# Second feed-forward stage: opening preparation moved into unit hooks, and accumulate-DMA splits for the first pair

A Trainium2 kernel in Tile, reviewed for correctness before it was run.

## The reference

~~~python
import jax, jax.numpy as jnp
from jax import lax
import numpy as np
D_MODEL = 1024
BATCH = 1
SEQ = 512
DEPTH = 1
CHUNK = 64
D_PLE = 256
D_FF = 2816
D_CONV = 512
CONV_WIDTH = 31
N_HEADS_GLA = 4
D_GLA_K = 256
D_GLA_V = 512
HEAD_K = D_GLA_K // N_HEADS_GLA
HEAD_V = D_GLA_V // N_HEADS_GLA
GATE_RANK = 16
GATE_TAU = 16.0
D_MIX = D_CONV + D_GLA_V
D_IN = 2 * D_CONV + 2 * D_GLA_K + 2 * D_GLA_V + GATE_RANK
EPS = 1e-6
SPLIT_POINTS = (
    D_CONV,
    2 * D_CONV,
    2 * D_CONV + D_GLA_K,
    2 * D_CONV + 2 * D_GLA_K,
    2 * D_CONV + 2 * D_GLA_K + D_GLA_V,
    2 * D_CONV + 2 * D_GLA_K + 2 * D_GLA_V,
)
kernel_name = "hymba_conformer_gla_macaron_block"
def _rmsnorm(x, g):
    xf = x.astype(jnp.float32)
    y = xf * lax.rsqrt(jnp.mean(xf * xf, axis=-1, keepdims=True) + EPS)
    return (y * g.astype(jnp.float32)).astype(x.dtype)
def _layernorm(x, g, b):
    xf = x.astype(jnp.float32)
    mu = jnp.mean(xf, axis=-1, keepdims=True)
    var = jnp.mean(jnp.square(xf - mu), axis=-1, keepdims=True)
    y = (xf - mu) * lax.rsqrt(var + EPS)
    return (y * g.astype(jnp.float32) + b.astype(jnp.float32)).astype(x.dtype)
def _swiglu(x, w_in, w_out):
    gate, up = jnp.split(x @ w_in, 2, axis=-1)
    return (jax.nn.silu(gate) * up) @ w_out
def _conv_module(a, b, w_dw, b_dw, ln_g, ln_b):
    glu = a * jax.nn.sigmoid(b)
    y = lax.conv_general_dilated(
        glu, w_dw[:, None, :],
        window_strides=(1,),
        padding=((CONV_WIDTH - 1, 0),),
        dimension_numbers=("NWC", "WIO", "NWC"),
        feature_group_count=D_CONV,
    ) + b_dw
    return jax.nn.silu(_layernorm(y, ln_g, ln_b))
def _to_chunks(t, n_heads):
    bsz, seq, width = t.shape
    return t.reshape(bsz, seq // CHUNK, CHUNK, n_heads, width // n_heads).transpose(0, 1, 3, 2, 4)
def _gla(q, k, v, r, g_lr, w_gate_up, b_gate, o_norm):
    bsz, seq, _ = q.shape
    f32 = jnp.float32
    log_a = jax.nn.log_sigmoid((g_lr @ w_gate_up + b_gate).astype(f32)) / GATE_TAU
    qc = _to_chunks(q.astype(f32), N_HEADS_GLA) * (HEAD_K ** -0.5)
    kc = _to_chunks(k.astype(f32), N_HEADS_GLA)
    vc = _to_chunks(v.astype(f32), N_HEADS_GLA)
    cum = jnp.cumsum(_to_chunks(log_a, N_HEADS_GLA), axis=3)
    e_pos = jnp.exp(cum)
    e_neg = jnp.exp(-cum)
    q_dec = qc * e_pos
    a_low = jnp.einsum("bnhtd,bnhsd->bnhts", q_dec, kc * e_neg)
    a_up = jnp.einsum("bnhtd,bnhsd->bnhts", qc * e_neg, kc * e_pos)
    pos = jnp.arange(CHUNK)
    scores = jnp.where(pos[:, None] >= pos[None, :], a_low, a_up)
    o_intra = jnp.einsum("bnhts,bnhsv->bnhtv", scores, vc)
    cum_end = cum[:, :, :, -1:, :]
    kv = jnp.einsum("bnhsd,bnhsv->bnhdv", kc * jnp.exp(cum_end - cum), vc)
    decay = jnp.exp(cum_end[:, :, :, 0, :])
    def step(state, inp):
        dec, kv_c = inp
        return dec[..., None] * state + kv_c, state
    s0 = jnp.zeros((bsz, N_HEADS_GLA, HEAD_K, HEAD_V), f32)
    _, s_prev = lax.scan(step, s0, (jnp.moveaxis(decay, 1, 0), jnp.moveaxis(kv, 1, 0)))
    s_prev = jnp.moveaxis(s_prev, 0, 1)
    o_inter = jnp.einsum("bnhtd,bnhdv->bnhtv", q_dec, s_prev)
    o = (o_intra + o_inter).transpose(0, 1, 3, 2, 4).reshape(bsz, seq, N_HEADS_GLA, HEAD_V)
    o = o * lax.rsqrt(jnp.mean(o * o, axis=-1, keepdims=True) + EPS)
    o = o * o_norm.astype(f32).reshape(N_HEADS_GLA, HEAD_V)
    return (o.reshape(bsz, seq, D_GLA_V) * jax.nn.silu(r.astype(f32))).astype(q.dtype)
def setup_inputs(seed: int = 0) -> dict:
    key = jax.random.key(seed)
    ks = jax.random.split(key, 24)
    f32 = jnp.float32
    def w(k, shape, fan_in):
        return jax.random.normal(k, shape, f32) * (fan_in ** -0.5)
    def gain(k, shape):
        return 1.0 + 0.05 * jax.random.normal(k, shape, f32)
    def bias(k, shape, scale=0.02):
        return scale * jax.random.normal(k, shape, f32)
    return {
        "x": jax.random.normal(ks[0], (BATCH, SEQ, D_MODEL), f32),
        "p": jax.random.normal(ks[1], (DEPTH, BATCH, SEQ, D_PLE), f32),
        "ffn1_norm": gain(ks[2], (DEPTH, D_MODEL)),
        "ffn1_w_in": w(ks[3], (DEPTH, D_MODEL, 2 * D_FF), D_MODEL),
        "ffn1_w_out": w(ks[4], (DEPTH, D_FF, D_MODEL), D_FF),
        "mix_norm": gain(ks[5], (DEPTH, D_MODEL)),
        "w_in": w(ks[6], (DEPTH, D_MODEL, D_IN), D_MODEL),
        "conv_w": w(ks[7], (DEPTH, CONV_WIDTH, D_CONV), CONV_WIDTH),
        "conv_b": bias(ks[8], (DEPTH, D_CONV)),
        "conv_ln_g": gain(ks[9], (DEPTH, D_CONV)),
        "conv_ln_b": bias(ks[10], (DEPTH, D_CONV)),
        "gate_w_up": w(ks[11], (DEPTH, GATE_RANK, D_GLA_K), GATE_RANK),
        "gate_b": bias(ks[12], (DEPTH, D_GLA_K), 0.1),
        "gla_norm": gain(ks[13], (DEPTH, D_GLA_V)),
        "w_out": w(ks[14], (DEPTH, D_MIX, D_MODEL), D_MIX),
        "ffn2_norm": gain(ks[15], (DEPTH, D_MODEL)),
        "ffn2_w_in": w(ks[16], (DEPTH, D_MODEL, 2 * D_FF), D_MODEL),
        "ffn2_w_out": w(ks[17], (DEPTH, D_FF, D_MODEL), D_FF),
        "ple_norm": gain(ks[18], (DEPTH, D_MODEL)),
        "ple_w_gate": w(ks[19], (DEPTH, D_MODEL, D_MODEL), D_MODEL),
        "ple_w_proj": w(ks[20], (DEPTH, D_PLE, D_MODEL), D_PLE),
        "final_norm": gain(ks[21], (D_MODEL,)),
    }
def reference(x, p, ffn1_norm, ffn1_w_in, ffn1_w_out, mix_norm, w_in, conv_w, conv_b,
              conv_ln_g, conv_ln_b, gate_w_up, gate_b, gla_norm, w_out, ffn2_norm,
              ffn2_w_in, ffn2_w_out, ple_norm, ple_w_gate, ple_w_proj, final_norm):
    h = x
    for i in range(DEPTH):
        h = h + 0.5 * _swiglu(_rmsnorm(h, ffn1_norm[i]), ffn1_w_in[i], ffn1_w_out[i])
        z = _rmsnorm(h, mix_norm[i]) @ w_in[i]
        conv_a, conv_gt, q, k, v, r, g_lr = jnp.split(z, SPLIT_POINTS, axis=-1)
        y_conv = _conv_module(conv_a, conv_gt, conv_w[i], conv_b[i], conv_ln_g[i], conv_ln_b[i])
        y_gla = _gla(q, k, v, r, g_lr, gate_w_up[i], gate_b[i], gla_norm[i])
        h = h + jnp.concatenate([y_conv, y_gla], axis=-1) @ w_out[i]
        h = h + 0.5 * _swiglu(_rmsnorm(h, ffn2_norm[i]), ffn2_w_in[i], ffn2_w_out[i])
        gate = jax.nn.sigmoid(_rmsnorm(h, ple_norm[i]) @ ple_w_gate[i])
        h = h + gate * (p[i] @ ple_w_proj[i])
    return _rmsnorm(h, final_norm)
_drawn_inputs = setup_inputs
def setup_inputs(seed=0):
    import zlib
    import numpy as np
    out = dict(_drawn_inputs(seed))
    spreads = {}
    factors = {'conv_b': 4.328,
     'conv_ln_g': 2.813,
     'conv_ln_b': 7.918,
     'gate_b': 4.252,
     'gla_norm': 3.4,
     'ffn2_norm': 3.552,
     'ple_norm': 7.471}
    for name, (base, spread) in spreads.items():
        noise = np.random.default_rng([zlib.crc32(name.encode()), seed]).standard_normal(out[name].shape)
        drawn = base * np.exp(spread * noise) if base else spread * noise
        out[name] = __import__('jax').numpy.asarray(drawn.astype(out[name].dtype))
    for name, factor in factors.items():
        out[name] = (out[name] * factor).astype(out[name].dtype)
    return out
~~~

## The kernel before

This version passed the check below.

Parts that the change does not touch are left out, as marked.

~~~python
from contextlib import ExitStack
import concourse.bass as bass
import concourse.tile as tile
from concourse import mybir
from concourse.masks import make_identity
from concourse._compat import with_exitstack
F32 = mybir.dt.float32
F32R = mybir.dt.float32r
I32 = mybir.dt.int32
AF = mybir.ActivationFunctionType
ALU = mybir.AluOpType
PSUM = bass.MemoryType.PSUM
P = 128
SEQ = 512
D = 1024
DC = D // P
DFF = 2816
D_CONV = 512
WIDTH = 31
PAD = WIDTH - 1
HK = 64
HV = 128
CH = 64
NCH = SEQ // CH
TB = SEQ // P
RANK = 16
D_PLE = 256
EPS = 1e-6
HALF = SEQ // 2
CUTS = ((0, 4), (4, 8), (8, 12), (12, 16), (16, 22))
class Ordered:
    def __init__(self, tc, engine):
        self.tc, self.engine, self.on, self.last, self.latest = tc, engine, False, None, None
    def __getattr__(self, name):
        call = getattr(self.engine, name)
        def run(*args, **kwargs):
            inst = call(*args, **kwargs)
            if self.on:
                if self.last is not None:
                    self.behind(inst, self.last)
                self.last = inst
# ... lines 42 to 44 left out
    def behind(self, inst, first):
        self.tc.add_manual_dep(inst.ins, first.ins.name,
# ... lines 47 to 49 left out
def block_kernel(ctx: ExitStack, tc: tile.TileContext, a: dict, out: bass.AP):
# ... lines 51 to 55 left out
    cp = ctx.enter_context(tc.tile_pool(name="const", bufs=1))
    big = ctx.enter_context(tc.tile_pool(name="big", bufs=1))
    wp = ctx.enter_context(tc.tile_pool(name="w", bufs=1))
    tp = ctx.enter_context(tc.tile_pool(name="tmp", bufs=2))
# ... lines 60 to 65 left out
    NA = 20
    NCV = 4
    other = {}
    whole_of = {}
    def bt2(dt=F32R, s="a"):
        t = big.tile([P, 2, SEQ], dt, tag="A", bufs=NA, name=nm(s))
# ... lines 72 to 74 left out
    def bt(dt=F32, s="a"):
        if dt not in other:
            t, other[dt] = bt2(dt, s)
            return t
        return other.pop(dt)
    def cvt(dt=F32, s="cv"):
        return big.tile([P, SEQ], dt, tag="CV", bufs=NCV, name=nm(s))
    def tmp(s, w=SEQ, dt=F32, bufs=2):
        return tp.tile([P, w], dt, tag=s, bufs=bufs, name=nm(s))
# ... lines 84 to 86 left out
    def region(*names):
        for level, name in enumerate(names):
            if len(stack) <= level or stack[level][0] != name:
                close_to(level)
                es = ExitStack()
                stack.append((name, es, es.enter_context(tc.tile_pool(name=nm("p" + name), bufs=1, space=PSUM))))
        return stack[len(names) - 1][2]
    def psum(pool_, n, shape, tag="mm"):
        return pool_.tile(shape, F32, tag=tag, bufs=n, name=nm("pd" if len(shape) == 3 else "ps"))
# ... lines 96 to 121 left out
    ident = cp.tile([P, P], F32, name="ident")
    make_identity(nc, ident)
    ones = cp.tile([P, 1], F32, name="ones")
    pool.memset(ones, 1.0)
    negh = cp.tile([P, 16], F32, name="negh")
# ... lines 127 to 130 left out
    col0 = cp.tile([P, DC], F32, name="colx")
    nc.scalar.dma_start(out=col0, in_=a["columns"][:, 0:DC])
    col = cp.tile([P, ncol + 4 * WIDTH - DC], F32, name="col")
# ... lines 134 to 141 left out
    warm = cp.tile([P, 1], F32, name="warm")
# ... lines 143 to 145 left out
    for _ in range(9):
        pe.matmul(idle[:, 0:P], zeros, zeros, start=True, stop=True)
    def split(src, s, alloc=bt):
        hi, lo = bt2(s=s) if alloc is bt else (alloc(F32R, s + "H"), alloc(F32R, s + "L"))
        h_, l_ = hi, lo
# ... lines 151 to 165 left out
    def raw(nk, ncol):
        return wp.tile([P, 1024], F32, tag="raw", bufs=6, name=nm("wr"))[:, :nk * ncol].rearrange(
# ... lines 168 to 174 left out
    def high(r3):
        nk, nc_ = r3.shape[1], r3.shape[2]
        hi = wp.tile([P, 1024], F32R, tag="wh", bufs=6, name=nm("wh"))
        lo = wp.tile([P, 1024], F32R, tag="wl", bufs=6, name=nm("wl"))
# ... lines 179 to 217 left out
    def rsqrt_mean(ss, n, w, bufs=3, between=None):
# ... lines 219 to 221 left out
        pool.tensor_tensor(out=rs, in0=ms, in1=negh[:, :w], op=ALU.pow)
        if between is not None:
            between()
        return rs
    def spread(col, copy=True):
        ps = aux()
        for j in range(TB):
            pe.transpose(ps[:, j * P:(j + 1) * P], col[:, j:j + 1].to_broadcast([P, P]), ident)
        if not copy:
            return ps
        bc = tmp("bc", bufs=1)
# ... lines 233 to 291 left out
    T_KEYS = {"t2": (1, 1), "t3": (0, 1), "t1": (0, 0), "t4": (1, 0)}
    class Right:
# ... lines 294 to 315 left out
        def sums2(self, jp, last=True):
            t1, b12 = self.raw[0, 0, jp], self.raw[0, 1, jp]
            b21, b22 = self.raw[1, 0, jp], self.raw[1, 1, jp]
            sub(b12, b22, b12)
            sub(b22, b22, t1)
            if not last:
                return lambda: sub(b21, b21, b22)
            sub(b21, b21, b22)
        def split(self, *names):
            for name in names:
                op = self.op[name] = []
# ... lines 327 to 349 left out
    class Left:
        def __init__(self, w, f):
            self.w, self.f, self.done, self.cut = w, f, {}, {}
        def fetch(self, *names):
            for name in names:
                if not hasattr(self, name):
                    c0 = self.f * P + (DFF if name[1] == "2" else 0)
                    setattr(self, name, load(self.w, 4 * (name[2] == "2"), 4, c0, 2 * P))
        def sum(self, out, x, y, op=ALU.subtract):
            dve.tensor_tensor(out=out, in0=x, in1=y, op=op)
        def tile(self):
            return wp.tile([P, 1024], F32, tag="sm", bufs=2, name=nm("sm")).rearrange("p (k c) -> p k c", k=4)
        def part(self, name, engine=None):
            if name not in self.done:
                self.done[name] = low(self.cut.pop(name, None) or high(getattr(self, name)), engine or dve)
            return self.done[name]
        def cast(self, *names):
            for name in names:
                self.cut[name] = high(getattr(self, name))
        def add_part(self, *names):
            for name in names:
                self.done[name] = added(self.cut.pop(name, None) or high(getattr(self, name)))[:2]
        def s12(self):
            if hasattr(self, "s1"):
                return
            self.sum_first()
# ... lines 376 to 378 left out
        def load_s1(self):
            self.s1, c0 = self.whole(), (self.f * P + DFF) // (2 * P)
            nc.sync.dma_start(out=self.s1, in_=self.w[c0, :, 0:4])
            pool.dma_start(out=self.s1, in_=self.w[c0, :, 4:8], accum_op=ALU.add)
        def minus(self, name, of):
            to = getattr(self, of) if of == "a21" else self.whole()
# ... lines 385 to 388 left out
        def sum_first(self):
            self.s1, self.s2 = self.tile(), self.tile()
            self.sum(self.s1, self.a21, self.a22, ALU.add)
        def sum_second(self):
            self.sum(self.s2, self.s1, self.a11)
        def s3_(self):
            if hasattr(self, "s3"):
# ... lines 396 to 398 left out
        def s4_(self):
            if hasattr(self, "s4"):
                return
            self.s4 = self.a12
            self.sum(self.s4, self.a12, self.s2)
    ffn1_in = a["ffn1_w_in"]
    hT = [big.tile([P, SEQ], F32, tag="H", bufs=DC, name=nm("h")) for _ in range(DC)]
# ... lines 406 to 414 left out
    def split_w(k, n, copy=act.copy, cols=1):
        if k % 2 == 0:
            wpart.append([wp.tile([P, 1024], F32R, tag=t, bufs=6, name=nm(t)).rearrange("p (k c) -> p k c", k=2)
# ... lines 418 to 434 left out
    for c in (4, 6):
        load_x(c)
        load_x(c + 1)
        load_w(c, 2)
    w1 = Left(ffn1_in, 2)
    w1.fetch("a11", "a21")
    x_rows = []
    gwu = cp.tile([P, 2 * P], F32, name="gwu")
    def more_loads():
        sp.on = True
        w1.fetch("a22", "a12")
        for t in range(TB):
            x_rows.append(whole_of[id(bt2(F32, "xr")[0])][1].rearrange("p k c -> p (k c)"))
# ... lines 448 to 454 left out
    for c in range(DC):
# ... lines 456 to 464 left out
        if c == 4:
            more_loads()
    xb = Right(hg, "ffn1_norm")
    steps = xb.steps()
    ssx = tmp("ssx", 16, bufs=1)[:, :TB]
    def squared_rows(t):
        act.activation(tmp("sq", 2 * SEQ), x_rows[t], AF.Square, accum_out=ssx[:, t:t + 1])
    w2 = Left(ffn1_in, 4)
    w2.fetch("a11", "a12")
    steps[0]()
    xb.sums1(0)
    w1.part("a11")
    xb.pieces(1, 0)
    xb.sums2(0)
    w1.sum_first()
    xb.pieces(0, 1)
    xb.pieces(1, 1)
    xb.sums1(1)
    w1.cast("a12")
    squared_rows(0)
    xb.sums2(1)
    w1.sum_second()
    w1.part("a12")
    squared_rows(1)
    squared_rows(2)
    squared_rows(3)
    mid = [rsqrt_mean(ssx, D, TB)]
    xb.split("t2")
    w1.part("s2")
    w2.cast("a11")
    w2.add_part("a12")
    w2.fetch("a21", "a22")
    w2.load_s1()
    made = []
    def constants():
        mean = cp.tile([P, P], F32R, name="mean")
        pool.memset(mean.bitcast(F32), 1.0 / D_CONV)
        m1, m2 = (bt(s="m1")[:, 0:4 * CH].rearrange("p (c t) -> p c t", t=CH) for _ in range(2))
        mask = cp.tile([P, 4, CH], I32, name="mask")
        pool.memset(m1, 1.0)
        pool.memset(m2, 1.0)
        pool.affine_select(out=m1, in_=m1, compare_op=ALU.is_gt, fill=0.0, base=0,
                           pattern=[[0, 4], [-1, CH]], channel_multiplier=1)
        pool.affine_select(out=m2, in_=m2, compare_op=ALU.is_gt, fill=0.0, base=-CH,
                           pattern=[[0, 4], [-1, CH]], channel_multiplier=1)
        pool.tensor_copy(mask[0:CH], m1[0:CH])
        pool.tensor_copy(mask[CH:P], m2[CH:P])
        nbias = cp.tile([P, 2], F32, name="nbias")
        for j in range(2):
            dve.tensor_scalar(nbias[:, j:j + 1], vec("gate_b", j), -1.0, None, ALU.mult)
        made[:] = mean, mask, nbias
    AHEAD = 4
# ... lines 517 to 534 left out
    def ffn(w_in, w_out, x, gname, given, first, rsb, hooks, start, far={}, casts={}, adds=(), sums={}):
# ... lines 536 to 546 left out
        def times_row(src, i, name):
            o = tmp(name)
            dve.tensor_tensor(out=two(o), in0=two(src), in1=row(i), op=ALU.mult)
            return o
        def silu(g):
            s = tmp("s")
            act.activation(s, g, AF.Silu)
# ... lines 554 to 570 left out
        def gated_block(p, s, u, i):
            if not hasattr(p, "m"):
                p.m = tmp("m", 2 * SEQ, bufs=1).rearrange("p (f c) -> p f c", f=2)
            dve.tensor_tensor(out=p.m[:, i], in0=u, in1=s, op=ALU.mult)
        def snap(ps, name, rest=None):
            if name == "sq":
                o = rest if rest is not None else two(tmp(name, 2 * SEQ))
                if len(ps.shape) == 2 and rest is None:
                    act.copy(o[:, 0], ps)
                else:
                    act.copy(o, ps)
                return o
            o = tmp(name, bufs=1)
            act.copy(o, ps)
            return o
        def gated(p, s, u, i):
            if not hasattr(p, "m"):
                p.m = tmp("m", 2 * SEQ, bufs=1).rearrange("p (f c) -> p f c", f=2)
            dve.tensor_tensor(out=p.m[:, :, i * HALF:(i + 1) * HALF], in0=two(u), in1=two(s), op=ALU.mult)
        def act_parts(p, adding=False):
            c = [c for c, (f0, f1) in enumerate(CUTS) if f0 <= p.f < f1][0]
            to = cvt if c % 2 == 0 and p.f == CUTS[c][0] else bt
            if not adding:
                p.acts = [split(p.m[:, f, :], "act", to) for f in range(2)]
                return
            p.acts = []
            for f in range(2):
                hi, lo = bt2(s="act") if to is bt else (to(F32R, "actH"), to(F32R, "actL"))
                p.acts.append(added((hi, lo, p.m[:, f, :]))[:2])
                act.copy(hi, p.m[:, f, :])
        def m1(p):
            mode[0] = 2 if p.wide else 1
            if p.wide and p.odd and p is pairs[end]:
                p.y = doubles()
            p.x = (doubles if p.odd else double)() if p.wide else (bank if p.f else fixed)()
            mul2(p.x, p.part("a11"), x.op["b11"], True, False)
            p.a = p.both = snap(p.x, "sq")
            if not p.wide:
                p.a = p.both[:, 0]
        def m2(p):
            if not (p.wide and p.odd and p is pairs[end]):
                p.y = doubles() if p.wide else (fixed if p is pairs[start + 1] else bank)()
            mul2(p.y, p.part("a12"), x.op["b21"], True, True)
            def gate0():
                p.s0 = silu(plus(p.y, p.a, 0, "g1"))
            if p is pairs[start]:
                after["m5", start] = [lambda: p.cast("s4"), lambda: act_parts(pairs[0], True) if start else None, gate0]
                return []
            if p.wide:
                held = []
                after["m7", p.f // 2] = [lambda: held.append(plus(p.y, p.a, 0, "g1"))]
                def gate1():
                    p.s0 = silu(held[0])
                after["m5", p.f // 2] = [gate1]
                return []
            if p is pairs[start + 1]:
                after["m6", p.f // 2] = [lambda: held.append(plus(p.y, p.a, 0, "g1"))]
                after["m6+", p.f // 2] = lambda: setattr(p, "s0", silu(held[0]))
                held = []
                return []
            return [gate0]
        def m6(p):
            mul2(p.x, p.part("s2"), x.op["t2"], False, False, True)
            p.u2 = snap(p.x, "sq" if p.wide else "u2")
        def m7(p):
            p.w = doubles() if p.wide and not p.odd else double()
            mul2(p.w, p.part("s3"), x.op["t3"], True, False)
        def m5(p):
            mul2(p.x, p.part("s1"), x.op["t1"], False, False, True)
            p.u = plus(p.w, snap(p.x, "sq", None if p.wide else p.both[:, 1]), 1, "u1")
        def m4(p):
            mul2(p.w, p.part("a22"), x.op["t4"], False, True)
            gated(p, p.s0, plus(p.w, p.u2, 0, "u1"), 0)
        def m3(p):
            mul2(p.x, p.part("s4"), x.op["b22"], False, True, True)
            if p.wide:
                o = tmp("g1")
                act.copy(two(o), p.x[:, :, 0:HALF])
                dve.tensor_tensor(out=two(o), in0=p.x[:, :, HALF:], in1=two(o), op=ALU.add)
                dve.tensor_tensor(out=two(o), in0=two(o), in1=row(1), op=ALU.mult)
                if p is not pairs[end]:
                    after["m6", p.f // 2 + 1] = [lambda: act_parts(p)]
                def gate1():
                    p.s1 = silu(o)
                return [gate1, lambda: gated(p, p.s1, p.u, 1)] + ([lambda: act_parts(p)] if p is pairs[end] else [])
            elif p is pairs[start]:
                o = times_row(p.x, 1, "g1")
                after["m6", p.f // 2 + 1] = (after.pop(("m6", p.f // 2 + 1), [])
                                             + [lambda: gated(p, silu(o), p.u, 1), lambda: act_parts(p)]
                                             + [after.pop(("m6+", p.f // 2 + 1), lambda: None)])
                return []
            else:
                s = silu(times_row(p.x, 1, "g1"))
            if p is pairs[end]:
                return [lambda: gated(p, s, p.u, 1), lambda: act_parts(p)]
            after["m6", p.f // 2 + 1] = [lambda: act_parts(p)]
            return [lambda: gated(p, s, p.u, 1)]
        USES = {"m1": ("a11", m1), "m2": ("a12", m2), "m6": ("s2", m6), "m7": ("s3", m7), "m5": ("s1", m5),
                "m4": ("a22", m4), "m3": ("s4", m3)}
        def unit(kind, i):
            p = pairs[i]
            def go(run):
                left = run(p)
                for f in after.pop((kind, i), ()):
                    f()
                hooks.get((kind, i), lambda *_: None)()
                return left
            part, run = USES[kind]
            before = []
            if kind in ("m1", "m2"):
                before.append((7, lambda: p.fetch(part)))
            elif kind == "m6":
                before += [(9, lambda: p.fetch("a21", "a22")), (sums.get((kind, i), 6), p.s12)]
            elif kind in ("m7", "m3"):
                before.append((sums.get((kind, i), 6), p.s3_ if kind == "m7" else p.s4_))
            if (kind, i) in casts:
                before.append((casts[kind, i], lambda: p.cast(part)))
            make = p.add_part if (kind, i) in adds else p.part
            before.append((far.get((kind, i), AHEAD + (kind == "m5")), lambda: make(part)))
            return before, lambda: go(run)
        def second(cut):
            f0, f1 = cut
            last = f1 == CUTS[-1][1]
            kn = f1 - f0
            nk = kn // 2 if last else kn
            ps = {}
            def piece(n, g, begin, final, key=None):
                def get():
                    got[f0, n, g] = load(w_out, f0 + g * nk, nk, n * P, 2 * P)
                def make():
                    got[f0, n, g] = parts(got[f0, n, g])
                def run():
                    left = []
                    wh, wl = got.pop((f0, n, g))
                    if begin and last and n in (2, 4):
                        ps[n], ps[n + 1] = parted((double if n == 4 and pairs[end].odd else doubles)())
                    elif begin:
                        ps[n], ps[n + 1] = fixed(), fixed()
                    def products(i):
                        cs = slice(i * P, (i + 1) * P)
                        for kk in range(nk):
                            k = g * nk + kk
                            f = f0 + k
                            mm3(ps[n + i], wh[:, kk, cs], wl[:, kk, cs], *pairs[f // 2].acts[f % 2],
                                k == 0, k == kn - 1)
                    def add_to(i):
                        h = hT[n + i]
                        dve.scalar_tensor_tensor(out=h, in0=ps[n + i], scalar=0.5, in1=h,
                                                 op0=ALU.mult, op1=ALU.add)
                        if last:
                            hi, lo = bt2(s="hg")
                            act.activation(hi, h, AF.Copy, scale=vec(gname, n + i))
                            left.append((h, hi, lo, vec(gname, n + i)))
                    for i in range(2):
                        products(i)
                        if final and not (last and n in (2, 4)):
                            add_to(i)
                    if final and last and n in (2, 4):
                        add_to(0)
                        add_to(1)
                    if key:
                        hooks.get(key, lambda *_: None)()
                    if not left:
                        return []
                    def lower():
                        for h, hi, lo, g in left:
                            dve.scalar_tensor_tensor(out=lo, in0=h, scalar=g, in1=hi.bitcast(F32),
                                                     op0=ALU.mult, op1=ALU.subtract)
                            nhg.append((hi, lo))
# ... lines 740 to 745 left out
                return [(7, get), (AHEAD, make)], run
            if not last:
                return [piece(n, 0, True, True, ("g2", f0) if n == 0 else None) for n in range(0, DC, 2)]
            return ([piece(n, 0, True, False, ("last", n)) for n in range(0, 6, 2)],
# ... lines 750 to 752 left out
        def add(kind, i):
            if 0 <= i < npair and (kind, i) not in had:
                had.add((kind, i))
                units.append(unit(kind, i))
        cut_of = {f1 // 2 - 1: (f0, f1) for f0, f1 in CUTS}
        due = []
        for unit_ in (("m1", start), ("m2", start), ("m1", start + 1)):
            add(*unit_)
        for i in range(start, npair):
            add("m1", i)
            add("m2", i)
            add("m6", i)
            add("m7", i)
# ... lines 766 to 769 left out
            elif i == start:
                add("m2", i + 1)
            units += due[:1]
            if i == start:
                add("m2", i + 1)
            add("m4", i)
            add("m3", i)
# ... lines 777 to 782 left out
        def first_out(norm_of_rows):
            got["rsb"] = norm_of_rows
            hooks.get(("first", 0), lambda *_: None)()
            if not start:
                return
            g, u = zip(*((scaled(first[i][0], "g1"), scaled(first[i][1], "u1")) for i in range(2)))
            s = [silu(v) for v in g]
            for i in range(2):
                gated_block(p0, s[i], u[i], i)
        opening = ("m2", 1) if start else ("m7", 0)
        more = hooks.get(opening, lambda *_: None)
        hooks[opening] = lambda *_: (more(), first_out(rsb()))
        drive(units)
        mode[0], turn_no[0] = 0, 0
# ... lines 797 to 799 left out
    def sums_hooks(x, names, at):
        h = {}
        for name, key in zip(names, at):
            h[key] = lambda *_, name=name: x.split(name)
        return h
    hooks = sums_hooks(xb, ("t3", "t1", "t4"), (("m1", 1), ("m1", 2), ("m6", 1)))
    hooks.update({("first", 0): lambda *_: w1.cast("a22"),
                  ("m6", 1): lambda *_: (w2.minus("s2", "a11"), w2.add_to("s2", "s1"),
                                         w2.minus("s3", "a21"), w2.add_to("s3", "a11"), xb.split("t4"))})
    hooks.update({("m3", 3): lambda *_: constants(),
                  ("m4", 10): lambda *_: w_ahead.append(ahead(w_in, D_CONV, 2 * P)),
                  ("last", 4): lambda *_: w_ahead.append(ahead(w_in, 0, 2 * P))})
    FAR = {("m5", 1): 3, ("m3", 1): (2, 9), ("m6", 2): 3, ("m7", 2): 3, ("m3", 2): (2, 9), ("m5", 2): (4, 9), ("m4", 2): (5, 1), ("m1", 3): 3, ("m2", 3): 3}
    SUMS = {("m3", 1): 5, ("m3", 2): 4}
    CASTS = {("m6", 2): 3, ("m7", 2): 3, ("m1", 3): 4}
    ADDS = {("m4", 2), ("m4", 9), ("m2", 10)}
    hg, norm = ffn(ffn1_in, a["ffn1_w_out"], xb, "mix_norm", {0: Left(ffn1_in, 0), 1: w1, 2: w2},
                   (ps0[:2], ps0[2:]), lambda: spread(mid[0]), hooks, 1, FAR, CASTS, ADDS, SUMS)
    pool.on = False
    mean, mask, nbias = made
    C_Q, C_K = 2 * D_CONV, 2 * D_CONV + 256
# ... lines 821 to 838 left out
    APART = (0, 0, 2, 2)
    def conv_steps(c):
        y, g, tap = acc[c], glu[c], cw[:, c * WIDTH:(c + 1) * WIDTH]
        if not APART[c]:
            dve.tensor_scalar(y, g, tap[:, PAD:WIDTH], vec("conv_b", c), ALU.mult, ALU.add)
            yield
# ... lines 845 to 850 left out
    def taps(n):
        for _ in range(n):
            if not conv:
                return
            i = turn[0] % min(2, len(conv))
# ... lines 856 to 979 left out
    def end_decay(j):
# ... lines 981 to 985 left out
        dc = cp.tile([P, NCH], F32, name=nm("decay"))
# ... lines 987 to 1150 left out
    def early_parts():
# ... lines 1152 to 1155 left out
        wh, wl = (wp.tile([P, 1024], F32R, tag="sm", bufs=2, name=nm("sm")).rearrange("p (k c) -> p k c", k=2)
# ... lines 1157 to 1248 left out
    dve.tensor_tensor(out=acc012, in0=acc012, in1=acc[3], op=ALU.add)
    acch, accl = split(acc012, "sum")
    low(wo[3])
    ffn2_in = a["ffn2_w_in"]
    wf = {i: Left(ffn2_in, 2 * i) for i in range(2)}
    w0, w1 = wf[0], wf[1]
    w0.fetch("a11", "a12", "a21", "a22")
    w1.fetch("a11", "a12")
    first_part(4, wo[4])
    mub = aux()
# ... lines 1259 to 1272 left out
    def ln_sums():
        lln.append(rsqrt_mean(colsum([sqs[0]]), D_CONV, TB))
        w0.sum_first()
        w0.sum_second()
    def ln_out():
        rln = spread(lln[0], copy=False)
# ... lines 1279 to 1281 left out
                dve.tensor_tensor(out=t, in0=acc[c], in1=rln, op=ALU.mult)
                for y in (hi, t):
                    act.activation(y, t, AF.Silu, bias=vec("conv_ln_b", c), scale=vec("conv_ln_g", c))
                mix[c] = hi, lo
                yc.append(t)
            if c:
                hi, lo = mix[c - 1]
                dve.tensor_tensor(out=lo, in0=yc[c - 1], in1=hi.bitcast(F32), op=ALU.subtract)
        low(wo[7])
    first_part(3, wo[3], {6: ln_sums})
    first_part(6, wo[6], {5: ln_out})
    norm = Norm()
    nhg, later, squares = [], [], []
    def wout_h(n, ps):
        h = hT[n]
        dve.tensor_tensor(out=h, in0=ps, in1=h, op=ALU.add)
        g, (hi, lo) = vec("ffn2_norm", n), bt2(s="hg")
        act.activation(hi, h, AF.Copy, scale=g)
        sq = norm.acc if n == 0 else bt(s="sq")
        act.activation(sq, h, AF.Square)
        squares.append(sq)
        flush()
        def lower():
            dve.scalar_tensor_tensor(out=lo, in0=h, scalar=g, in1=hi.bitcast(F32), op0=ALU.mult, op1=ALU.subtract)
            nhg.append((hi, lo))
        later.append(lower)
    def flush():
        for f in later:
            f()
        later.clear()
    w0.s3_()
    w0.part("a11")
    w0.part("a12")
    w0.add_part("s2")
    for k in range(4):
        for n in range(3):
            w, ps = half[n]
            wh, wl = rows_of(w, k)
            pe.matmul(ps, wh, mix[k][0], start=False, stop=False)
            pe.matmul(ps, wl, mix[k][0], start=False, stop=False)
        for n in range(3):
            pe.matmul(half[n][1], rows_of(half[n][0], k)[0], mix[k][1], start=False, stop=(k == 3))
    pT, p_raw = [], []
    def load_p():
        for k in range(2):
            p_raw.append(bt(s="p"))
            nc.sync.dma_start(out=p_raw[k], in_=a["pT"][k * P:(k + 1) * P])
    def split_p(k):
        pT.append(split(p_raw[k], "pT"))
    def squares_in(n):
        for _ in range(n):
            dve.tensor_tensor(out=norm.acc, in0=norm.acc, in1=squares.pop(1), op=ALU.add)
    for n in range(7):
        if n > 2:
            part(half[n][1], half[n][0], range(0, 4), False, True)
        wout_h(n, half[n][1])
        if n == 3:
            w0.add_part("s3")
        elif n == 4:
            w1.add_part("a11")
        if n > 3:
            squares_in(2)
    first_part(7, wo[7])
    part(half[7][1], half[7][0], range(0, 4), False, True)
    xb = Right(None, "ffn2_norm")
    xb.pieces(0, 0)
    xb.pieces(0, 1)
    wout_h(7, half[7][1])
    xb.sums1(0)
    xb.sums1(1)
    flush()
    hg = nhg
    xb.take(hg)
    mode[0] = 1
    close_to(1)
    mid = []
    xb.pieces(1, 0)
    b21 = [xb.sums2(0, False)]
    xb.pieces(1, 1)
    b21.append(xb.sums2(1, False))
    xb.split("t2")
    w1.add_part("a12")
    w1.fetch("a21", "a22")
    w1.load_s1()
    xb.split("t3")
    squares_in(1)
    xb.split("t1")
    for f in b21:
        f()
    hooks = {}
    hooks.update({("first", 0): lambda *_: w0.cast("a22"),
                  ("m6", 0): lambda *_: (mid.append(norm.rows()), w1.minus("s2", "a11"), w1.add_to("s2", "s1"),
                                         w1.minus("s3", "a21"), w1.add_to("s3", "a11"), xb.split("t4"))})
    hooks.update({("m7", 9): lambda *_: load_p(), ("m2", 10): lambda *_: split_p(0), ("m6", 10): lambda *_: split_p(1)})
    w_gate = a["ple_w_gate"]
    q11, q21, q12, q22, b11, b21, t2, wproj = ([] for _ in range(8))
    def narrow(tag, bufs, s_):
        return wp.tile([P, 1024], F32, tag=tag, bufs=bufs, name=nm(s_)).rearrange("p (k c) -> p k c", k=2)
    def quarter(to, k, e, tag="raw", bufs=6):
        for jp in range(2):
            to.append(narrow(tag, bufs, "wq"))
            fetch(to[-1], w_gate, 4 * k + 2 * jp, 2, e * SEQ, SEQ)
    praw, s1, n2, gfin = [], [], [], []
    def project_in():
        for e in range(2):
            praw.append([bt(s="pw") for _ in range(2)])
            for k in range(2):
                nc.sync.dma_start(out=praw[e][k], in_=a["ple_w_proj"][0][k * P:(k + 1) * P, e * SEQ:(e + 1) * SEQ])
    def project(e):
        hi, lo = (wp.tile([P, 1024], F32R, tag=t, bufs=6, name=nm(t)).rearrange("p (k c) -> p k c", k=2)
                  for t in ("wh", "wl"))
        for k in range(2):
            act.copy(hi[:, k], praw[e][k])
            dve.tensor_tensor(out=lo[:, k], in0=praw[e][k], in1=hi[:, k].bitcast(F32), op=ALU.subtract)
        wproj.append((hi, lo))
    HS = [slice(h * HALF, (h + 1) * HALF) for h in range(2)]
    def row_sums(jp):
        s1.append(two(bt(s="s1")))
        n2.append(two(bt(s="n2")))
        for jj in range(2):
            c = 2 * jp + jj
            x1, n = s1[jp][:, jj], n2[jp][:, jj]
            act.activation(x1, hT[4 + c][:, HS[1]], AF.Copy, scale=vec("ple_norm", 4 + c))
            for h, op, out_ in ((1, ALU.add, x1), (0, ALU.subtract, n)):
                dve.scalar_tensor_tensor(out=out_, in0=hT[c][:, HS[h]], scalar=vec("ple_norm", c), in1=x1,
                                         op0=ALU.mult, op1=op)
    def q_high(to, src, jp):
        to.append(added(high(src[jp])))
    def first_sum(jp):
        sub(q11[jp], q12[jp], q11[jp])
    def second_sum(jp):
        t2.append(narrow("sm", 2, "sm"))
        sub(t2[jp], q11[jp], q22[jp])
    def third_sum(jp):
        act.mul(q12[jp], q12[jp], -1.0)
        pool.dma_start(out=q12[jp], in_=q22[jp], accum_op=ALU.add)
    def final_in():
        for i in range(2):
            gfin.append(bt(s="gfin"))
            nc.sync.dma_start(out=gfin[i], in_=a["final_norm"][i * SEQ:(i + 1) * SEQ].partition_broadcast(P))
    def todo(*fs):
        return lambda *_: [f(*v) for f, *v in fs]
    hooks.update({("last", 2): todo((act.activation, warm, ones, AF.Sigmoid), (quarter, q11, 0, 0), (quarter, q21, 1, 0, "sm", 2), (quarter, q12, 0, 1)),
                  ("last", 4): todo((q_high, b11, q11, 0), (quarter, q22, 1, 1), (project_in,)),
                  ("rest", 0): todo((q_high, b11, q11, 1)),
                  ("rest", 2): todo((q_high, b21, q21, 0), (first_sum, 0), (third_sum, 0)),
                  ("rest", 4): todo((q_high, b21, q21, 1), (first_sum, 1), (third_sum, 1)),
                  ("rest", 6): todo((final_in,), (row_sums, 0))})
    hg, norm = ffn(ffn2_in, a["ffn2_w_out"], xb, "ple_norm", wf, None, lambda: spread(mid[0]), hooks, 0,
                   {("m5", 0): 3, ("m3", 0): (2, 9), ("m6", 1): 3, ("m7", 1): 3, ("m3", 1): (2, 9), ("m5", 1): (4, 9),
                    ("m4", 1): (5, 1), ("m1", 2): 3, ("m2", 2): 3},
                   {("m6", 1): 3, ("m7", 1): 3, ("m1", 2): 4}, {("m4", 1)}, {("m3", 0): 5, ("m3", 1): 4})
    def of_rows(k, h):
        return [tuple(t[:, HS[h]] for t in hg[4 * k + c]) for c in range(4)]
    a11, a12, a21, a22 = of_rows(0, 0), of_rows(1, 0), of_rows(0, 1), of_rows(1, 1)
    s3 = [None, None]
    def row_diff(jp):
        s3[jp] = two(bt(s="s3"))
        for jj in range(2):
            h = hT[2 * jp + jj]
            dve.tensor_tensor(out=s3[jp][:, jj], in0=h[:, HS[0]], in1=h[:, HS[1]], op=ALU.subtract)
    def row_last(jp):
        for jj in range(2):
            c = 4 + 2 * jp + jj
            dve.scalar_tensor_tensor(out=n2[jp][:, jj], in0=hT[c][:, HS[0]], scalar=vec("ple_norm", c),
                                     in1=n2[jp][:, jj], op0=ALU.mult, op1=ALU.add)
    def split_rows(src, jp):
        hi, lo = (two(t) for t in bt2(s="s"))
        act.copy(hi, src[jp])
        sub(lo, src[jp], hi.bitcast(F32))
# ... lines 1452 to 1490 left out
    def parts_of(t, e, z, pq, pt, c0=0, c1=SEQ, by=act):
        cs = slice(c0, c1)
        first = t not in hf
        if first:
            hn = hf[t] = cvt()
# ... lines 1496 to 1563 left out
    row_sums(1)
    t1, t3 = q11, q12
    n2_ = [x for jp in range(2) for x in split_rows(n2, jp)]
    project(0)
    m1 = [kept(p_, "sq") for p_ in x_]
    times(y_, a12, b21, first=True, last=True)
    b2 = [low(later_high(t)) if t is t2[1] else parts(t) for t in t2]
    pool.on, pool.last = True, None
    b3 = []
    for t in t3:
        b3.append(added(later_high(t)))
        squared = act.latest
    rs = norm.rows()
    i0 = inputs(0, 0)
    z0 = plus(y_[0], m1[0])
    i1 = inputs(1, 0, True)
    z1 = plus(y_[1], m1[1])
    times(x_, n2_, b2)
    row_diff(0)
    row_diff(1)
    s3_ = [x for jp in range(2) for x in split_diff(jp)]
    for jp in range(2):
        pool.dma_start(out=t2[jp], in_=w_gate[0, :, 4 + 2 * jp:6 + 2 * jp], accum_op=ALU.add)
    pool.on = False
    body(0, 0, z0, *i0)
    body(1, 0, z1, *i1)
    squared = act.latest
    b1 = [parts(t1[0])]
    both = tmp("m", 2 * SEQ, bufs=1).rearrange("p (f c) -> p f c", f=2)
    for i in range(2):
        act.copy(both[:, i], x_[i])
    w_ = [fixed(), fixed()]
    times(w_, s3_, b3, first=True)
    s1_ = split_rows(s1, 0)
    row_last(0)
    b1.append(parts(t1[1]))
    s1_ += split_rows(s1, 1)
    row_last(1)
    project(1)
    times(x_, s1_, b1)
    b4 = [low(later_high(t)) for t in t2]
    x5 = [kept(p_, "sq") for p_ in x_]
    squared = act.latest
# ... lines 1607 to 1657 left out
_INS = ["ple_w_proj", "final_norm"]
def layouts(v):
# ... lines 1660 to 1679 left out
    made["gate_up"] = np.tile(v["gate_w_up"][0], (P // RANK, 1))
    made["gate_down"] = np.concatenate([low_rank, np.zeros_like(low_rank)], axis=2)
    return {name: np.ascontiguousarray(t) for name, t in made.items()}
def kernel(**inputs):
# ... lines 1684 to 1688 left out
    for name, v in layouts({name: np.asarray(v) for name, v in inputs.items()}).items():
        arrays[f"in_{name}"] = v
        aps[name] = nc.dram_tensor(f"in_{name}", v.shape, mybir.dt.from_np(v.dtype), kind="ExternalInput").ap()
    out = nc.dram_tensor("out", (1, SEQ, D), F32, kind="ExternalOutput").ap()
# ... lines 1693 to 1697 left out
~~~

## The change

The change shortens the stretch before the first matmuls of the second feed-forward stage. Splitting of the right-hand sums t2, t3 and t1, the last square sum, the low part of `w1`'s a12 and the finishing b21 differences now run from hooks after units m1 and m2 of pair 0, so the tensor engine can start sooner. The low parts of `w0`'s s1 and of pair 0's activations are made with an accumulating DMA, which takes those subtractions off the vector engine.

~~~diff
--- before.py
+++ after.py
@@ -655,9 +655,9 @@
                 return [gate1, lambda: gated(p, p.s1, p.u, 1)] + ([lambda: act_parts(p)] if p is pairs[end] else [])
             elif p is pairs[start]:
                 o = times_row(p.x, 1, "g1")
                 after["m6", p.f // 2 + 1] = (after.pop(("m6", p.f // 2 + 1), [])
-                                             + [lambda: gated(p, silu(o), p.u, 1), lambda: act_parts(p)]
+                                             + [lambda: gated(p, silu(o), p.u, 1), lambda: act_parts(p, not start)]
                                              + [after.pop(("m6+", p.f // 2 + 1), lambda: None)])
                 return []
             else:
                 s = silu(times_row(p.x, 1, "g1"))
@@ -1358,18 +1358,12 @@
     xb.pieces(1, 0)
     b21 = [xb.sums2(0, False)]
     xb.pieces(1, 1)
     b21.append(xb.sums2(1, False))
-    xb.split("t2")
-    w1.add_part("a12")
     w1.fetch("a21", "a22")
     w1.load_s1()
-    xb.split("t3")
-    squares_in(1)
-    xb.split("t1")
-    for f in b21:
-        f()
-    hooks = {}
+    hooks = {("m1", 0): lambda *_: (xb.split("t2"), w0.add_part("s1"), xb.split("t3"), squares_in(1)),
+             ("m2", 0): lambda *_: (xb.split("t1"), w1.add_part("a12"), [f() for f in b21])}
     hooks.update({("first", 0): lambda *_: w0.cast("a22"),
                   ("m6", 0): lambda *_: (mid.append(norm.rows()), w1.minus("s2", "a11"), w1.add_to("s2", "s1"),
                                          w1.minus("s3", "a21"), w1.add_to("s3", "a11"), xb.split("t4"))})
     hooks.update({("m7", 9): lambda *_: load_p(), ("m2", 10): lambda *_: split_p(0), ("m6", 10): lambda *_: split_p(1)})
~~~

## The check

The check is the build for the chip, then a run in the instruction-level simulator with its race detector on. The run must end, and the outputs must be finite and agree with the reference within bounds. The ways it can end:

A. it passes
B. a data race: two accesses to the same memory (SBUF, PSUM or DRAM) that nothing orders, a PSUM bank conflict among them
C. a semaphore race: a wait that different increments can meet, or an increment or clear that is not ordered with a wait and can change what the wait sees
D. deadlock or hang: instructions wait on each other for ever, whether the build finds the cycle, the simulator stops, or the run times out
E. NaN or inf turns up in an output or on the way
F. wrong values: finite, but they differ from the reference by more than the check allows
G. a read of memory that was never written or still holds another tile's data, or an access out of bounds
H. the build refuses the kernel: no space, an operand or instruction that the hardware rules do not allow, or a check of the builder such as low-precision accumulation
I. the chip stops the program with an error

## The review, before the run

**Least trusted place: the deferred b21 sums.** `b21 = [xb.sums2(0, False)]` and `b21.append(xb.sums2(1, False))` collect two closures. Each one performs `sub(b21, b21, b22)` on the raw right-hand tiles. Before the change, `for f in b21: f()` ran them on the spot. Now the hook `("m2", 0): lambda *_: (..., [f() for f in b21])` looks up `b21` when it is called.

Between the lambda and the call stands `q11, q21, q12, q22, b11, b21, t2, wproj = ([] for _ in range(8))`. This rebinds the same local of `block_kernel` to an empty list. The hook fires inside `ffn(ffn2_in, ...)`, in `drive(units)`, which comes after that line. The new list is first filled by `("rest", 2): todo((q_high, b21, q21, 0), ...)`, long after m2 of pair 0. The comprehension therefore iterates over nothing, and no instruction is emitted for either difference.

**What that does to the numbers.**
- `sums2` leaves t3 = b22 − b12 and t2 = b22 − t1. With t1 = b12 − b11 in the usual Winograd scheme, t2 = b22 − b12 + b11.
- t4 must be b21 − t2, stored at `T_KEYS["t4"] = (1, 0)`.
- `xb.split("t4")` in the ("m6", 0) hook now splits plain b21. That tile is written and finite, so nothing reports it.
- Every pair's `m4` does `mul2(p.w, p.part("a22"), x.op["t4"], False, True)`, so the product lacks −a22·t2.
- The result goes through `gated(..., 0)`, which is the up projection for tokens 0–255 in all 22 feature tiles.
- For similar block variances the correct value has variance about 2 units (two K halves) and the missing term about 3. The error exceeds the signal. It passes through 0.5·swiglu into the residual, and `final_norm` cannot hide it.

**Other late-bound names.** `xb`, `w0`, `w1`, `mid` and `squares_in` keep their meaning until `ffn` returns. `norm` is rebound only by the result of `ffn`.

**Hook timing.** m1(0), m2(0) and m1(1) precede m6(0). t2 and t3 are split after m1(0) and t1 after m2(0), so each exists before m6, m7 and m5 read it. The `opening` wrapper for start 0 sits on ("m7", 0), so it replaces neither new hook.

**Squares.** Eight are appended and six are popped in the n = 4..6 trips. The hook pops the last, before `norm.rows()` in the m6(0) hook. This is safe.

**Weight slots.** `wh` and `wl` have 6 buffers. a11, a12, s2 and s3 of `w0` plus a11 of `w1` make five, and s1 is the sixth. `w1`'s a12 is the seventh and takes the slot of `w0`'s a11, whose reader m1(0) is already issued. No cycle is visible. The later `part("s1")` for m5 finds `done` filled.

**Early s1.** `w0.sum_first()` wrote it in `ln_sums`. The tile is read as it stands and is not reused before the DMA reads it, because tile tracking orders that.

**`act_parts(p, not start)`.** For start 0 this selects the adding branch. The allocations are the same four CV tiles as `split` would take. The first stage already runs this branch on pair 0. `m` has one buffer, so the next pair's first `gated` waits for the DMA, which costs time only. The accumulate is issued from the Pool queue, where the Trainium skill's "DMA: Bandwidth & Descriptors" places accumulating and casting DMAs.

**Races and PSUM.** No bank, accumulation flag or hand-written semaphore changes. Dependencies come from tile accesses. The missing subtraction removes a writer and leaves no unordered access.

Chances: A 3%, B 1%, C 0.5%, D 3%, E 0.5%, F 90%, G 1%, H 0.8%, I 0.2%.

Forecast: F.

## The result

The version gave wrong values.

~~~text
output 0 (1, 512, 1024): relative error 5.475e-01 (under 2e-2 is asked for); farthest at (0, 29, 115): -2.606144666671753 for 1.2417808771133423
~~~

## The repair

A later version passed the same check. Against the failing version:

~~~diff
--- before.py
+++ after.py
@@ -535,19 +535,19 @@
     def ffn(w_in, w_out, x, gname, given, first, rsb, hooks, start, far={}, casts={}, adds=(), sums={}):
         norm = Norm()
         nhg, squares = [], []
         got = {}
         npair = DFF // (2 * P)
         after = {}
         end = npair - 1
         pairs = {i: given.get(i) or Left(w_in, 2 * i) for i in range(npair)}
         for i, p in pairs.items():
-            p.wide, p.odd = start + 2 <= i, (i - start) % 2
+            p.wide, p.odd = i > 2, (i - 3) % 2
         def row(i):
             return got['rsb'][:, i * HALF:(i + 1) * HALF].unsqueeze(1).to_broadcast([P, 2, HALF])
         def times_row(src, i, name):
             o = tmp(name)
             dve.tensor_tensor(out=two(o), in0=two(src), in1=row(i), op=ALU.mult)
             return o
         def silu(g):
             s = tmp("s")
             act.activation(s, g, AF.Silu)
@@ -610,31 +610,31 @@
         def m2(p):
             if not (p.wide and p.odd and p is pairs[end]):
                 p.y = doubles() if p.wide else (fixed if p is pairs[start + 1] else bank)()
             mul2(p.y, p.part("a12"), x.op["b21"], True, True)
             def gate0():
                 p.s0 = silu(plus(p.y, p.a, 0, "g1"))
             if p is pairs[start]:
                 after["m5", start] = [lambda: p.cast("s4"), lambda: act_parts(pairs[0], True) if start else None, gate0]
                 return []
+            held = []
+            def gate():
+                held.append(plus(p.y, p.a, 0, "g1"))
+            def gate1():
+                p.s0 = silu(held[0])
             if p.wide:
-                held = []
-                after["m7", p.f // 2] = [lambda: held.append(plus(p.y, p.a, 0, "g1"))]
-                def gate1():
-                    p.s0 = silu(held[0])
-                after["m5", p.f // 2] = [gate1]
+                after["m7", p.f // 2], after["m5", p.f // 2] = [gate], [gate1]
                 return []
-            if p is pairs[start + 1]:
-                after["m6", p.f // 2] = [lambda: held.append(plus(p.y, p.a, 0, "g1"))]
-                after["m6+", p.f // 2] = lambda: setattr(p, "s0", silu(held[0]))
-                held = []
+            if p is not pairs[start + 1]:
+                after["m5", p.f // 2] = [gate, lambda: p.cast("s4"), gate1]
                 return []
-            return [gate0]
+            after["m6", p.f // 2], after["m6+", p.f // 2] = [gate], gate1
+            return []
         def m6(p):
             mul2(p.x, p.part("s2"), x.op["t2"], False, False, True)
             p.u2 = snap(p.x, "sq" if p.wide else "u2")
         def m7(p):
             p.w = doubles() if p.wide and not p.odd else double()
             mul2(p.w, p.part("s3"), x.op["t3"], True, False)
         def m5(p):
             mul2(p.x, p.part("s1"), x.op["t1"], False, False, True)
             p.u = plus(p.w, snap(p.x, "sq", None if p.wide else p.both[:, 1]), 1, "u1")
@@ -647,23 +647,25 @@
                 o = tmp("g1")
                 act.copy(two(o), p.x[:, :, 0:HALF])
                 dve.tensor_tensor(out=two(o), in0=p.x[:, :, HALF:], in1=two(o), op=ALU.add)
                 dve.tensor_tensor(out=two(o), in0=two(o), in1=row(1), op=ALU.mult)
                 if p is not pairs[end]:
                     after["m6", p.f // 2 + 1] = [lambda: act_parts(p)]
                 def gate1():
                     p.s1 = silu(o)
                 return [gate1, lambda: gated(p, p.s1, p.u, 1)] + ([lambda: act_parts(p)] if p is pairs[end] else [])
-            elif p is pairs[start]:
+            elif p.f // 2 < 3 - start:
                 o = times_row(p.x, 1, "g1")
-                after["m6", p.f // 2 + 1] = (after.pop(("m6", p.f // 2 + 1), [])
-                                             + [lambda: gated(p, silu(o), p.u, 1), lambda: act_parts(p, not start)]
-                                             + [after.pop(("m6+", p.f // 2 + 1), lambda: None)])
+                then = [lambda: gated(p, silu(o), p.u, 1)]
+                held = [lambda: act_parts(p), after.pop(("m6+", p.f // 2 + 1), lambda: None)]
+                if p is pairs[0]:
+                    after["m5", 1], held = held, []
+                after["m6", p.f // 2 + 1] = after.pop(("m6", p.f // 2 + 1), []) + then + held
                 return []
             else:
                 s = silu(times_row(p.x, 1, "g1"))
             if p is pairs[end]:
                 return [lambda: gated(p, s, p.u, 1), lambda: act_parts(p)]
             after["m6", p.f // 2 + 1] = [lambda: act_parts(p)]
             return [lambda: gated(p, s, p.u, 1)]
         USES = {"m1": ("a11", m1), "m2": ("a12", m2), "m6": ("s2", m6), "m7": ("s3", m7), "m5": ("s1", m5),
                 "m4": ("a22", m4), "m3": ("s4", m3)}
@@ -763,18 +765,20 @@
             add("m2", i)
             add("m6", i)
             add("m7", i)
             add("m5", i)
             if i == end:
                 half, rest = second(cut_of[i])
                 units.append(half[0])
             elif i == start:
                 add("m2", i + 1)
+            elif i == 1:
+                add("m1", 2)
             units += due[:1]
             if i == start:
                 add("m2", i + 1)
             add("m4", i)
             add("m3", i)
             units += due[1:2]
             due = due[2:]
             if i in cut_of and i < end:
                 due += second(cut_of[i])
@@ -1344,33 +1348,34 @@
     first_part(7, wo[7])
     part(half[7][1], half[7][0], range(0, 4), False, True)
     xb = Right(None, "ffn2_norm")
     xb.pieces(0, 0)
     xb.pieces(0, 1)
     wout_h(7, half[7][1])
     xb.sums1(0)
     xb.sums1(1)
     flush()
+    squares_in(1)
     hg = nhg
     xb.take(hg)
     mode[0] = 1
     close_to(1)
     mid = []
     xb.pieces(1, 0)
-    b21 = [xb.sums2(0, False)]
+    for_t4 = [xb.sums2(0, False)]
     xb.pieces(1, 1)
-    b21.append(xb.sums2(1, False))
+    for_t4.append(xb.sums2(1, False))
     w1.fetch("a21", "a22")
     w1.load_s1()
-    hooks = {("m1", 0): lambda *_: (xb.split("t2"), w0.add_part("s1"), xb.split("t3"), squares_in(1)),
-             ("m2", 0): lambda *_: (xb.split("t1"), w1.add_part("a12"), [f() for f in b21])}
+    hooks = {("m1", 0): lambda *_: (xb.split("t2"), w0.add_part("s1"), xb.split("t3")),
+             ("m1", 1): lambda *_: (mid.append(norm.rows()), xb.split("t1"), [f() for f in for_t4])}
     hooks.update({("first", 0): lambda *_: w0.cast("a22"),
-                  ("m6", 0): lambda *_: (mid.append(norm.rows()), w1.minus("s2", "a11"), w1.add_to("s2", "s1"),
+                  ("m6", 0): lambda *_: (w1.minus("s2", "a11"), w1.add_to("s2", "s1"),
                                          w1.minus("s3", "a21"), w1.add_to("s3", "a11"), xb.split("t4"))})
     hooks.update({("m7", 9): lambda *_: load_p(), ("m2", 10): lambda *_: split_p(0), ("m6", 10): lambda *_: split_p(1)})
     w_gate = a["ple_w_gate"]
     q11, q21, q12, q22, b11, b21, t2, wproj = ([] for _ in range(8))
     def narrow(tag, bufs, s_):
         return wp.tile([P, 1024], F32, tag=tag, bufs=bufs, name=nm(s_)).rearrange("p (k c) -> p k c", k=2)
     def quarter(to, k, e, tag="raw", bufs=6):
         for jp in range(2):
             to.append(narrow(tag, bufs, "wq"))
@@ -1416,21 +1421,23 @@
     def todo(*fs):
         return lambda *_: [f(*v) for f, *v in fs]
     hooks.update({("last", 2): todo((act.activation, warm, ones, AF.Sigmoid), (quarter, q11, 0, 0), (quarter, q21, 1, 0, "sm", 2), (quarter, q12, 0, 1)),
                   ("last", 4): todo((q_high, b11, q11, 0), (quarter, q22, 1, 1), (project_in,)),
                   ("rest", 0): todo((q_high, b11, q11, 1)),
                   ("rest", 2): todo((q_high, b21, q21, 0), (first_sum, 0), (third_sum, 0)),
                   ("rest", 4): todo((q_high, b21, q21, 1), (first_sum, 1), (third_sum, 1)),
                   ("rest", 6): todo((final_in,), (row_sums, 0))})
     hg, norm = ffn(ffn2_in, a["ffn2_w_out"], xb, "ple_norm", wf, None, lambda: spread(mid[0]), hooks, 0,
-                   {("m5", 0): 3, ("m3", 0): (2, 9), ("m6", 1): 3, ("m7", 1): 3, ("m3", 1): (2, 9), ("m5", 1): (4, 9),
-                    ("m4", 1): (5, 1), ("m1", 2): 3, ("m2", 2): 3},
-                   {("m6", 1): 3, ("m7", 1): 3, ("m1", 2): 4}, {("m4", 1)}, {("m3", 0): 5, ("m3", 1): 4})
+                   {("m5", 0): 3, ("m3", 0): (2, 9), ("m2", 1): 3, ("m6", 1): 3, ("m7", 1): 2, ("m5", 1): 3,
+                    ("m4", 1): (5, 1), ("m1", 2): (2, 9), ("m3", 1): (2, 10), ("m2", 2): (3, 9), ("m6", 2): 3, ("m7", 2): 3,
+                    ("m5", 2): (4, 2), ("m4", 2): 4, ("m3", 2): (2, 9), ("m1", 3): 3},
+                   {("m6", 1): 3}, {("m4", 1), ("m4", 2)},
+                   {("m3", 0): 5, ("m3", 1): 4, ("m6", 2): 4, ("m7", 2): 4})
     def of_rows(k, h):
         return [tuple(t[:, HS[h]] for t in hg[4 * k + c]) for c in range(4)]
     a11, a12, a21, a22 = of_rows(0, 0), of_rows(1, 0), of_rows(0, 1), of_rows(1, 1)
     s3 = [None, None]
     def row_diff(jp):
         s3[jp] = two(bt(s="s3"))
         for jj in range(2):
             h = hT[2 * jp + jj]
             dve.tensor_tensor(out=s3[jp][:, jj], in0=h[:, HS[0]], in1=h[:, HS[1]], op=ALU.subtract)
~~~

## Which parts matter

Each of these was run through the same check:

- the repair without its part at lines 619 to 631 (from `if p.wide:`) of the failing version: passed the check
- the repair without its part at lines 656 to 660 (from `elif p is pairs[start]:`) of the failing version: passed the check
- the repair without its part at lines 772 to 772 (from `units += due[:1]`) of the failing version: passed the check
- only the part of the repair at lines 772 to 772 (from `units += due[:1]`) of the failing version: deadlocked ("DeadlockException: Deadlock detected! / Tile pd_881_5305 (needed by I-5306, InstMatmult from kernel.py::37) is waiting for a slot of tag 'mm' of pool 'pdouble_818' (bufs=1); all of that tag's slots are held by pd_872_5244. / Tile wr_897_5413 (needed by I-5414, InstDMACopy from kernel.py::37) is waiting for a slot of tag 'raw' of pool 'w' (bufs=6); all of that tag's slots are held by wr_850_5128, wr_851_5130, wr_856_5158, wr_876_5295, wr_891_5382, wr_896_5411.")
- only the part of the repair at lines 1353 to 1353 (from `hg = nhg`) of the failing version: was refused by the build ("IndexError: pop index out of range /   line 690, in <lambda>: return before, lambda: go(run) /   line 676, in go: hooks.get((kind, i), lambda *_: None)()")
- only the part of the repair at lines 1359 to 1427 (from `b21 = [xb.sums2(0, False)]`) of the failing version: gave wrong values ("output 0 (1, 512, 1024): relative error 5.403e-02 (under 2e-2 is asked for); farthest at (0, 333, 692): 0.4637342691421509 for 0.7745826840400696")

## Why

**The fault is a Python name that is bound again before a deferred call reads it.** The second feed-forward stage keeps two unfinished subtractions as closures: `b21 = [xb.sums2(0, False)]` and `b21.append(xb.sums2(1, False))`. Each closure is `lambda: sub(b21, b21, b22)` from `Right.sums2`. The old kernel ran them at once with `for f in b21: f()`. The change moves that into the ("m2", 0) hook as `[f() for f in b21]`.

A lambda looks the name up when it is called, and the hook is called inside `ffn(ffn2_in, ...)`. Before that call, the same function executes `q11, q21, q12, q22, b11, b21, t2, wproj = ([] for _ in range(8))`. The hook therefore walks an empty list, and neither subtraction is emitted. The new list is first filled at ("rest", 2), by `q_high`. Had it held those results when the hook ran, calling them as functions would have stopped the build.

**Arithmetic.** `sums2` first leaves t2 in `b22`. The deferred line turns `b21` into t4 = b21 − t2, at `T_KEYS["t4"]` = (1, 0). Without it, `xb.split("t4")` in the ("m6", 0) hook splits plain b21. That tile is written and finite, so no check on memory objects.

Every pair's `m4` multiplies `a22` by it, so −a22·t2 is missing from `gated(p, p.s0, plus(p.w, p.u2, 0, "u1"), 0)`. That is the up projection for tokens 0 to 255. The farthest point, token 29, lies in that half. `m5` reads `p.w` before `m4` adds to it, so the other half is spared.

**The cure.** Within the part at 1359 to 1427, renaming the list to `for_t4` lets the hook reach the closures. That is a true cure: it restores the missing instructions. That part alone brings the error from 5.475e-01 to 5.403e-02.

The remainder fits a hole which that partial run makes itself. The part drops `squares_in(1)` from the ("m1", 0) hook, while the replacement call sits at line 1353, which was not applied. One of eight square tiles is then never summed. The row mean is about one eighth low, and `rs` comes out about 7% high.

Line 1353 alone fails the other way. Eight squares are appended and six popped by n = 6. The seventh pop is the new line, and the hook's pop then gives "IndexError: pop index out of range". The failing version therefore counted its squares correctly. The two parts of the repair belong together only because the call was moved.

**Not the cause.** The repair passed without 619 to 631, without 656 to 660 and without 772. The second of these keeps `act_parts(p, not start)`, so the change's first hunk is cleared. The addition at 772 alone deadlocked at build over slots, which is a matter of that new unit order without its companions. The new `wide` and `odd` rule and the new lead tables look like scheduling work.

**Not settled.** The rename alone, with the failing version's hooks kept, is the smallest repair the evidence supports; it was not run. Nor was the repair without the `wide` part, nor 1353 joined only with 1359 to 1427.

## On a chip

A chip would compute the same wrong values with no error, because the two subtractions are missing from the program when it is built and no broken ordering or memory rule is seen in the printed code or reported by the check. This rests on the code; no chip run is shown.

## The review in hindsight

The review was right, in both letter and cause. The deciding step was to ask when the lambda reads `b21`, and then to look for other bindings of that name between the lambda and `drive(units)`. It found `q11, q21, q12, q22, b11, b21, t2, wproj = ([] for _ in range(8))` and followed the stale tile to `m4` and tokens 0–255, the half in which the farthest point lies.

Its count of the squares, eight appended and six popped with the hook taking the last, is borne out by the IndexError of the partial run. Its clearance of `act_parts(p, not start)` is borne out by the repair passing with that line kept.

One step rested on convention: "t1 = b12 − b11 in the usual Winograd scheme", since `sums1` is left out. The expanded form of t2 and the estimate of the size depend on it. The missing term −a22·t2 follows from the printed `sums2`.

## What to carry to other kernels

When inline work is moved into a lambda or hook, list every outer name the hook reads and search for each later binding of it before the hook fires; a short name used again in a long function is enough. A loop over a list that has become empty emits nothing and raises nothing, and an in-place update that is skipped can leave finite, written data, as it did here, where the comparison with the reference caught it. When a call that consumes a list is moved, count that it happens exactly once: here one partial run that had it twice was refused by the build, and one that had it not at all gave wrong values.
